# A change to a kernel

A Trainium2 kernel in Tile. Each change is traced through the code before it is run; then its result is given, and at the end why.

## The inputs

From the reference program:

~~~python
D_MODEL = 1024
BATCH = 1
SEQ = 128
DEPTH = 2
DEC_BATCH = 1
DEC_SEQ = 1024
PAST_LEN = 128
GRID_W = 64
BRANCH_W = 512
N_BRANCH = 3
SSM_P = 16
SSM_G = BRANCH_W // SSM_P
SSM_N = 64
N_DIR = 2
FOURIER_GROUPS = 4
FOURIER_C = BRANCH_W // FOURIER_GROUPS
HEAD_DIM = 64
N_HEADS = BRANCH_W // HEAD_DIM
N_KV = 2
KV_GROUP = N_HEADS // N_KV
KV_W = N_KV * HEAD_DIM
Q_BLOCK = 128
ROPE_THETA = 10000.0
EPS = 1e-6
DT_MIN = 1e-3
DT_MAX = 1e-1
SPLITS = (BRANCH_W, 2 * BRANCH_W, 3 * BRANCH_W, 4 * BRANCH_W, 5 * BRANCH_W,
          5 * BRANCH_W + KV_W, 5 * BRANCH_W + 2 * KV_W)
IN_WIDTH = 6 * BRANCH_W + 2 * KV_W
kernel_name = 'hybrid_s5_fnet_gqa_diffusion_step'
~~~

The reference program's inputs, by name, type and shape:

~~~text
x_prompt: float32 [1, 128, 1024]
x_sample: float32 [1, 1024, 1024]
cache_k: float32 [1, 2, 128, 2, 64]
cache_v: float32 [1, 2, 128, 2, 64]
state_ssm: float32 [1, 2, 2, 32, 64, 2]
c: float32 [1, 1024]
c_ctx: float32 [1024]
norm_g: float32 [2, 1024]
ada_w: float32 [2, 1024, 3072]
ada_b: float32 [2, 3072]
w_in: float32 [2, 1024, 3328]
ssm_a_re: float32 [2, 2, 32, 64]
ssm_a_im: float32 [2, 2, 32, 64]
ssm_log_dt: float32 [2, 2, 32]
ssm_b_re: float32 [2, 2, 32, 64, 16]
ssm_b_im: float32 [2, 2, 32, 64, 16]
ssm_c_re: float32 [2, 2, 32, 16, 64]
ssm_c_im: float32 [2, 2, 32, 16, 64]
ssm_d: float32 [2, 512]
glu_w: float32 [2, 512, 1024]
fnet_w: float32 [2, 512, 512]
q_gain: float32 [2, 64]
k_gain: float32 [2, 64]
w_branch: float32 [2, 3, 512, 1024]
merge_w: float32 [2, 1024, 3072]
merge_b: float32 [2, 3072]
w_out: float32 [2, 1024, 1024]
final_g: float32 [1024]
~~~

## The kernel

This version passes the check below. Parts that the changes do not touch are left out, as marked.

~~~python
import math
from contextlib import ExitStack, contextmanager
import numpy as np
import concourse.bass as bass
import concourse.tile as tile
from concourse import mybir
F = mybir.dt.float32
R = mybir.dt.float32r
AF = mybir.ActivationFunctionType
OP = mybir.AluOpType
AX = mybir.AxisListType
PSUM = bass.MemoryType.PSUM
DRAM = bass.MemoryType.DRAM
D = 1024
DEPTH = 2
SP = 128
SL = 1024
NT = SP + SL
BW = 512
KD = D // 128
HD = 64
NH = 8
NG = 32
SP_P = 16
NSTATE = 64
EPS = 1e-6
TS = [(0, 384), (384, 384), (768, 384)]
C_AIN, C_AG, C_FIN, C_FG, C_Q, C_KV, C_CG = 0, 512, 1024, 1536, 2048, 2560, 2816
TWO_PI = 2.0 * math.pi
MAGIC = 12582912.0
def _split12(a):
    a = np.ascontiguousarray(a, np.float32)
    bits = a.view(np.uint32).astype(np.uint64)
    hi = (((bits + 0x7FF + ((bits >> 12) & 1)) >> 12) << 12).astype(np.uint32).view(np.float32)
    return hi, (a - hi).astype(np.float32)
def shape_constants():
# ... lines 37 to 57 left out
    pos = np.concatenate([8 * c + 1, 8 * c + 2, 8 * c + 3, 8 * np.arange(65), 8 * c2 + 4])
    out = np.concatenate([8 * c + 1, 8 * c + 2, 8 * c + 3, 8 * c2, 8 * c2 + 4])
    k["alt"] = np.concatenate([np.where(pos % 2 == 0, sc, -sc), np.round(np.cos(np.pi * out / 2)) * sc]).astype(np.float32)[None]
    row = np.repeat(np.arange(SL // 64), 64).astype(np.float32)
    col = np.tile(np.arange(64), SL // 64).astype(np.float32)
# ... lines 63 to 73 left out
    k["sel"] = np.tile(np.eye(2, dtype=np.float32), (2, 1))
    return k
PACE = (1, 1)
HGB = 3
HELD = 2
NA = 1
QT = 20
def drive(*gens):
    live = [[0.0, g, float(t)] for g, t in gens]
    while live:
        e = min(live, key=lambda x: x[0])
        try:
            e[0] += (next(e[1]) or 1.0) / e[2]
        except StopIteration:
            live.remove(e)
class Program:
    def __init__(self, ctx, tc, I, O, dbg=None):
        self.ctx, self.tc, self.nc, self.I, self.O, self.dbg = ctx, tc, tc.nc, I, O, dbg or {}
        self.perm = ctx.enter_context(tc.tile_pool(name="perm", bufs=1))
        self.ps = ctx.enter_context(tc.tile_pool(name="ps", bufs=1, space=PSUM))
        self.dp = ctx.enter_context(tc.tile_pool(name="dr", bufs=1, space=DRAM))
        self.hh, self.hl = {}, {}
    def sb(self, tag, shape, dtype=F, bufs=1, pool=None):
        return (pool or self.perm).tile(shape, dtype, name=tag, tag=tag, bufs=bufs)
    def jo(self):
        return self.sb("jo", [128, 384], bufs=3)
    def jt(self, src):
        t = self.sb("jt", [128, 384], bufs=3)
        self.dma(t, src)
        return t
    def pst(self, tag, shape=(128, 512), dtype=F):
        return self.ps.tile(list(shape), dtype, name=tag, tag=tag, bufs={"pd": 2, "pt": 2, "pv": 1, "pa": 1}[tag])
    def dma(self, out, in_):
        if in_.dtype == R:
            out, in_ = out.bitcast(F), in_.bitcast(F)
        return self.nc.sync.dma_start(out, in_)
    def debug(self, name, ap, sl=None):
        if name in self.dbg:
            o = self.dbg[name]
            self.dma(o if sl is None else o[sl], ap)
    def act(self, out, in_, func=AF.Copy, bias=None, scale=None, accum=None):
        kw = {}
        if bias is not None:
            kw["bias"] = bias
        if scale is not None:
            kw["scale"] = scale
        if accum is not None:
            kw["accum_out"] = accum
        return self.nc.scalar.activation(out, in_, func, **kw)
    def tt(self, out, a, b, op, e=None):
        return (e or self.nc.vector).tensor_tensor(out=out, in0=a, in1=b, op=op)
    def stt(self, out, a, s, b, op0, op1, e=None, accum=None):
        kw = {} if accum is None else {"accum_out": accum}
        return (e or self.nc.vector).scalar_tensor_tensor(out, a, s, b, op0=op0, op1=op1, **kw)
    def sub_pool(self, out, a, hi):
        return self.tt(out, a, hi.bitcast(F), OP.subtract, e=self.nc.gpsimd)
    def split_sb(self, hi, lo, src):
        self.act(hi, src)
        self.sub_pool(lo, src, hi)
    def split_ps(self, hi, lo, src):
        self.act(hi, src)
        self.tt(lo, src, hi.bitcast(F), OP.subtract)
    def mm3(self, out, w, x, first, last):
        self.mm(out, w[0], x[0], first, False)
        self.mm(out, w[0], x[1], False, False)
        self.mm(out, w[1], x[0], False, last)
    def mm(self, out, w, x, first=True, last=True, **kw):
        return self.nc.tensor.matmul(out, w, x, start=first, stop=last, **kw)
    def tr(self, out, in_, ident=None):
        i = self.ident if ident is None else ident
        n = in_.shape[0]
        return self.nc.tensor.transpose(out, in_, i[:n, :n])
    def setup(self):
        nc, I = self.nc, self.I
# ... lines 148 to 195 left out
        self.xT_d = [self.dp.tile([D, NT], F, name=f"xTd{l}") for l in range(DEPTH)]
    def vec_cols(self, v):
        st = self.sb("fgst", [8, 128], pool=self.xp)
        self.dma(st, v.rearrange("(k p) -> k p", p=128))
        ps = self.pst("pv")
        self.tr(ps[:, :8], st)
        col = self.sb("fg", [128, 8], pool=self.xp)
        self.act(col, ps[:, :8])
        return col
    def wload(self, ap):
        nk = ap.shape[0] // 128
        st = self.sb("wst", [128, 4, 128], bufs=4)
        self.dma(st[:, :nk], ap.rearrange("(k p) n -> p k n", p=128))
        return st, nk
    def wsplit(self, st, nk):
        hi = self.sb("whi", [128, 4, 128], R, bufs=3)
        lo = self.sb("wlo", [128, 4, 128], R, bufs=3)
        self.act(hi[:, :nk], st[:, :nk])
        self.tt(lo[:, :nk], st[:, :nk], hi[:, :nk].bitcast(F), OP.subtract, e=self.nc.gpsimd)
        return hi, lo
    def dense_start(self):
        self.blocks, self.units, self.uload, self.usplit, self.upos = [], [], {}, {}, 0
        self.nl = self.nsplit = 0
    def dense_add(self, blocks):
        for b in blocks:
            b["u"] = []
            for ap in b["w"]:
                b["u"].append(len(self.units))
                self.units.append(ap)
            self.blocks.append(b)
    def dense_ahead(self, u, la=3, sa=1):
        while self.nl < min(len(self.units), u + la + 1):
            self.uload[self.nl] = self.wload(self.units[self.nl])
            self.nl += 1
        while self.nsplit < min(len(self.units), u + sa + 1):
            self.usplit[self.nsplit] = self.wsplit(*self.uload.pop(self.nsplit))
            self.nsplit += 1
# ... lines 233 to 256 left out
    def ada_alloc(self, l):
        if l not in self.mods:
            mod = self.sb(f"mod{l}", [128, 24, 2])
            A = self.sb(f"modA{l}", [128, 8, 2])
            self.mods[l] = dict(mod=mod, A=A, B=mod[:, 0:8], G=mod[:, 16:24])
    def ada_load(self, l, pool, bufs, o, k):
        st = self.sb("aw", [128, 2, 512], bufs=bufs, pool=pool)
        self.dma(st, self.I["ada_w"][l, 256 * k:256 * k + 256, 512 * o:512 * o + 512].rearrange("(a p) n -> p a n", p=128))
        return st
    def ada_first_gen(self, l, pool, parts):
        self.ada_alloc(l)
        units = [(o, k) for o in parts for k in range(4)]
        bufs, ld = 7, {}
        def load(i):
            ld[i] = self.ada_load(l, pool, bufs, *units[i])
            if i % 4 == 3:
                for t in ((3,), (4, 5), (), (6, 7, 8))[i // 4]:
                    self.load_x(t, t + 1)
        for i in range(bufs):
            load(i)
        pa = self.ps.tile([128, 3, 512], F, name="pa", tag="pa", bufs=1)
# ... lines 278 to 294 left out
    def ada_out(self, l, o, pc):
        mod, A = self.mods[l]["mod"], self.mods[l]["A"]
        s = slice(4 * o, 4 * o + 4)
        pcv = pc[:, :8].rearrange("p (m c) -> p m c", c=2)
        self.tt(mod[:, s], pcv, self.fv["ada_b", l][:, s][:, :, None].to_broadcast([128, 4, 2]), OP.add)
        if o in (2, 3):
            g = slice(4 * (o - 2), 4 * (o - 2) + 4)
            self.stt(A[:, g], mod[:, s], 1.0, self.fv["norm_g", l][:, g][:, :, None].to_broadcast([128, 4, 2]), OP.add, OP.mult)
    def ada_side_gen(self, l, pool, parts, bufs=3):
# ... lines 304 to 332 left out
    def load_x(self, t0, t1):
        I = self.I
        if t0 == 0:
            self.xt3 = [self.sb(f"hl{j}", [128, KD, 384]).rearrange("p k n -> p (k n)").rearrange("p (t d) -> p t d", t=3) for j in range(3)]
            self.xtok = [self.xt3[t // 3][:, t % 3] for t in range(9)]
        for t in range(t0, t1):
            src = (I["x_prompt"][0] if t == 0 else I["x_sample"][0]).rearrange("(c s) d -> s c d", s=8)
            self.dma(self.xtok[t], src if t == 0 else src[t - 1])
# ... lines 341 to 359 left out
    def ssq_alloc(self):
        return [self.sb(f"ssq{j}", [128, 384], pool=self.np_) for j in range(3)]
    def ssq_add(self, acc, j, k, x):
        if k == 0:
            self.act(acc[j], x, AF.Square)
        else:
            sq = self.sb("sq", [128, 384], bufs=2, pool=self.np_)
            self.act(sq, x, AF.Square)
            self.tt(acc[j], acc[j], sq, OP.add)
    def rstd_cols(self, ssq, n):
        ms = self.sb("ms", [128, 9], bufs=2)
        self.nc.vector.tensor_scalar(ms[:, :n], ssq, 1.0 / D, EPS, op0=OP.mult, op1=OP.add)
        r = self.sb("rs", [128, 9], bufs=2)
        self.tt(r[:, :n], ms[:, :n], self.half9[:, :n], OP.pow, e=self.nc.gpsimd)
        return r
    def rstd_rows(self, r, bufs=2):
        pb = self.pst("pt")
        for i in range(3):
            self.tr(pb[:, 128 * i:128 * i + 128], r[:, i:i + 1].to_broadcast([128, 128]))
        rb = self.sb("rb", [128, 384], bufs=bufs, pool=self.np_)
        self.act(rb, pb[:, :384])
        return rb
    def rstd_of(self, acc, j):
        ps = self.pst("pv")
        for i in range(3):
            self.mm(ps[:, i:i + 1], acc[j][:, 128 * i:128 * i + 128], self.ones)
        return self.rstd_cols(ps[:, :3], 3)
    def h_tiles(self, js=(0, 1, 2)):
        for j in js:
            self.hh[j] = self.sb(f"hh{j}", [128, KD, 384], R)
            self.hl[j] = self.sb(f"hl{j}", [128, KD, 384], R)
    def h_unit(self, l, j, k, x, rb, tmp):
        A, B = self.mods[l]["A"], self.mods[l]["B"]
        for (o, w, c) in (((0, 128, 0), (128, 256, 1)) if j == 0 else ((0, 384, 1),)):
            q = slice(o, o + w)
            if rb is None:
                self.nc.vector.tensor_scalar(tmp[:, q], x[:, q], A[:, k, c:c + 1], None, op0=OP.mult)
            else:
                self.stt(tmp[:, q], x[:, q], A[:, k, c:c + 1], rb[:, q], OP.mult, OP.mult)
            self.act(self.hh[j][:, k, q], tmp[:, q], AF.Identity, bias=B[:, k, c:c + 1])
            self.stt(self.hl[j][:, k, q], tmp[:, q], B[:, k, c:c + 1], self.hh[j][:, k, q].bitcast(F), OP.add, OP.subtract)
    def xr_tile(self):
        return self.sb("xr", [128, 384], bufs=3, pool=self.np_)
    def h_gen(self, l, xT, acc, js):
        yield 4000
        for j in js:
            self.h_tiles((j,))
            r = self.rstd_of(acc, j)
            yield 4000
            rb = self.rstd_rows(r)
            for k in range(KD):
                self.h_unit(l, j, k, xT[:, k, 384 * j:384 * j + 384], rb, self.xr_tile())
                yield 900
    def rb_first(self, ssq, j):
        c = slice(3 * j, 3 * j + 3)
        self.tt(ssq[:, 0, c], ssq[:, 0, c], ssq[:, 1, c], OP.add)
        self.rb[j] = self.rstd_rows(self.rstd_cols(ssq[:, 0, c], 3), 3)
    def xr_first(self, xT, k):
        self.tt(self.xr0[:, k], xT[:, k, 0:384], self.rb[0], OP.mult)
    def h_first(self, xT, j, k):
        if j == 0:
            self.h_unit(0, j, k, self.xr0[:, k], None, self.xr_tile())
        else:
            self.h_unit(0, j, k, xT[:, k, 384 * j:384 * j + 384], self.rb[j], self.xr_tile())
    def rhs_h(self, k, j):
        return self.hh[j][:, k], self.hl[j][:, k]
    def colblk(self, w, c0, b, nk=8):
        return [w[512 * u:512 * u + 512, c0 + 128 * b:c0 + 128 * b + 128] for u in range(nk // 4)]
    def dma_rows(self, d, b, j, t, store):
        r = slice(128 * b, 128 * b + 128)
        if not isinstance(d, tuple):
            parts = [(d[r, 384 * j:384 * j + 384], t)]
        elif j == 0:
            parts = [(d[0][r], t[:, 0:128]), (d[1][r, 0:256], t[:, 128:384])]
        else:
            parts = [(d[1][r, 384 * j - 128:384 * j + 256], t)]
        for m, v in parts:
            self.dma(*((m, v) if store else (v, m)))
    def store_blocks(self, w, c0, nb, dst, func, rhs=None, nk=8):
        out = []
        for b in range(nb):
            def evac(j, ps, b=b):
                o = self.jo()
                self.act(o, ps, func)
                self.dma_rows(dst, b, j, o, True)
            out.append(dict(w=self.colblk(w, c0, b, nk), nk=nk, rhs=rhs or self.rhs_h, evac=evac))
        return out
    def ssm_setup_gen(self, l):
        nc, I, P = self.nc, self.I, self.gp
        V = nc.vector
        S = {}
        def small(n, shape=(128, 32), tmp=True):
            return self.sb("sst_" + n if tmp else "ss_" + n, list(shape), pool=P if tmp else self.ep if n == "EB" else self.sp)
        lam = {}
# ... lines 454 to 480 left out
        c1 = float(np.float32(6.28125))
# ... lines 482 to 502 left out
        def cmul(orr, oi, ar, ai, br, bi, n):
            self.tt(t1[:, :n], ar, br, OP.mult)
            self.tt(t2[:, :n], ai, bi, OP.mult)
            self.tt(orr, t1[:, :n], t2[:, :n], OP.subtract)
            self.tt(t1[:, :n], ar, bi, OP.mult)
            self.tt(t2[:, :n], ai, br, OP.mult)
            self.tt(oi, t1[:, :n], t2[:, :n], OP.add)
        for m in (1, 2, 4):
            bc = lambda r: pw[:, r, m:m + 1].to_broadcast([128, m, 32])
            cmul(pw[:, 0, m + 1:2 * m + 1], pw[:, 1, m + 1:2 * m + 1], pw[:, 0, 1:m + 1], pw[:, 1, 1:m + 1], bc(0), bc(1), m)
        S["AR"], S["AI"] = small("AR", (128, 2, 32), False), small("AI", (128, 2, 32), False)
        for r in range(2):
            self.act(S["AR"][:, r], pw[:, 0, 8])
        self.act(S["AI"][:, 0], pw[:, 1, 8], scale=-1.0)
        self.act(S["AI"][:, 1], pw[:, 1, 8])
        S["EB"], S["EC"] = small("EB", (128, 2, 32, 8), False), small("EC", (128, 2, 32, 8), False)
        pT = pw.rearrange("p r k g -> p r g k")
        for r in range(2):
# ... lines 521 to 538 left out
        self.tt(qi, qi, den, OP.mult)
        S["B"] = small("B", (128, 33, 2, 16), False)
        V.memset(S["B"][:, 32], 0.0)
        b = {}
# ... lines 543 to 556 left out
        for nm, sgn in (("re", 1.0), ("im", -1.0)):
            S["C" + nm] = small("C" + nm, (128, 32, 16), False)
            for o in range(4):
                t = self.sb("ss_c", [128, 2, 64], bufs=2, pool=P)
# ... lines 561 to 564 left out
                yield 110
        S["D"] = small("D", (128, 8), False)
        V.memset(S["D"], 0.0)
        for qd in range(4):
            self.dma(S["D"][32 * qd:32 * qd + 16], I["ssm_d"][l].rearrange("(i q p) -> q p i", q=4, p=16)[qd])
        self.S = S
        yield 100
    def u_load(self, a_d, o):
        U = self.sb("ssU", [128, 8, 145], bufs=2, pool=self.gp)
        self.nc.vector.memset(U[:, :, 16:17], 0.0)
        r = slice(128 * o, 128 * o + 128)
        self.dma(U[:, :, 0:16], a_d[0][r].rearrange("(g p) (s c) -> (p s) g c", p=16, s=8))
        self.dma(U[:, :, 17:145], a_d[1][r].rearrange("(g p) (s c) -> (p s) g c", p=16, s=8))
        return U
    def outer(self, a, b, c, d, g0, x):
        e4 = lambda x: x[:, g0:g0 + 4][:, :, None, :].to_broadcast([128, 4, 16, 8])
        f4 = lambda x: x[:, g0:g0 + 4, :, None].to_broadcast([128, 4, 16, 8])
        y = self.sb("ss_o2", [128, 4, 16, 8], bufs=1, pool=self.gp)
        self.tt(x, e4(a), f4(b), OP.mult)
        self.tt(y, e4(c), f4(d), OP.mult, e=self.nc.gpsimd)
        return y
    def state_gen(self, l, a_d):
        nc, S = self.nc, self.S
# ... lines 588 to 592 left out
        for i in range(8):
            g0 = 4 * i
            if i % 2 == 0 and i // 2 + 1 < 4:
                Us[i // 2 + 1] = self.u_load(a_d, i // 2 + 1)
            xr, xi = (self.sb("ss_o" + r, [128, 4, 16, 8], bufs=1, pool=self.gp) for r in "ri")
# ... lines 598 to 601 left out
            BA = self.sb("ss_BA", [128, 2, 4, 128], bufs=1, pool=self.gp)
# ... lines 603 to 608 left out
            U = Us[i // 2]
            for q in range(4):
                g = g0 + q
                ps = self.pst("pv") if q % 2 else self.ps.tile([128, 3, 512], F, name="pa", tag="pa", bufs=1)[:, 0]
                for r in range(2):
                    self.mm(ps[:, 145 * r:145 * r + 145], BA[:, r, q], U[:, g % 8])
                pr = ps[:, :290].rearrange("p (r c) -> p r c", r=2)
                self.act(H[0:64, :, g, 1:146], pr[0:64])
# ... lines 617 to 621 left out
    def scan_gen(self, l):
        S, H = self.S, self.H
        for k in range(128):
            n = 2 if k < 16 else 1
            if n == 2:
                cur, nxt = H[:, :, :, k:k + 18:17], H[:, :, :, k + 1:k + 19:17]
                AR = S["AR"][:, :, :, None].to_broadcast([128, 2, 32, 2])
                AI = S["AI"][:, :, :, None].to_broadcast([128, 2, 32, 2])
            else:
                cur, nxt = H[:, :, :, k + 17:k + 18], H[:, :, :, k + 18:k + 19]
                AR, AI = S["AR"][:, :, :, None], S["AI"][:, :, :, None]
# ... lines 633 to 640 left out
    def finals(self, l):
        H = self.H
        fin = self.sb("ss_fin", [128, 2, 32], pool=self.gp)
        self.tc.keep_in_program_order(self.nc.vector.tensor_copy(fin, H[:, :, :, 16]))
        o = self.sb("qk_sq", [32, 2, 64, 2], pool=self.gp)
        for r in range(2):
            ps = self.pst("pv")
            self.tr(ps[:32, :128], fin[:, r])
            self.act(o[:, :, :, r], ps[:32, :128].rearrange("g (d n) -> g d n", d=2))
        self.dma(self.O[4][0, l].rearrange("d g n r -> g d n r"), o)
    def ssm_out_gen(self, l, a_d, y_d):
        nc, S, H = self.nc, self.S, self.H
        tp_d = self.dp.tile([8, 128, 8, 128], F, name=f"tpd{l}")
        Er, Ei = S["EC"][:, 0], S["EC"][:, 1]
        Cr, Cn = S["Cre"], S["Cim"]
        CK = self.sb("ss_CK", [128, 2, 4, 15, 16], pool=self.gp)
# ... lines 657 to 660 left out
        def coef_gen(i):
# ... lines 662 to 664 left out
            CA = self.sb("ss_CA", [128, 2, 4, 16, 8], bufs=3, pool=self.gp)
            ca[i] = CA
            for r, (a, b, op) in enumerate(((Cr, Cn, OP.add), (Cn, Cr, OP.subtract))):
                y = self.sb("ss_o2", [128, 4, 16, 8], bufs=1, pool=self.gp)
                self.tt(CA[:, r], e4(Er), f4(a), OP.mult)
# ... lines 670 to 677 left out
        def toeplitz(i):
            ps = self.pst("pt")
            Bf = S["B"].rearrange("p g r c -> p (g r c)")
            for r in range(2):
                for q in range(4):
                    c0 = (4 * i + q) * 32 + 16 * r
                    self.mm(ps[32 * q:32 * q + 32, :240], Bf[:, c0:c0 + 32],
                            CK[:, r, q].rearrange("p j c -> p (j c)"), r == 0, r == 1, tile_position=(0, 32 * q))
            KV = self.sb("ss_KV", [128, 240], bufs=2, pool=self.gp)
            self.act(KV[:, 0:112], ps[:, 0:112])
# ... lines 688 to 692 left out
            T = self.sb("ss_TP", [128, 4, 16, 8], bufs=2, pool=self.gp)
# ... lines 694 to 696 left out
        def turned(g):
            t = self.sb("ss_Hg", [128, 2, 145], bufs=HGB, pool=self.gp)
            nc.vector.tensor_copy(t[0:64], H[0:64, :, g, 0:145])
            nc.vector.tensor_copy(t[64:128, :, 16:145], H[64:128, :, g, 145:16:-1])
            nc.vector.tensor_copy(t[64:128, :, 0:16], H[64:128, :, g, 15::-1])
            hg[g] = t
        def out_gen(i):
# ... lines 704 to 706 left out
            Y = self.Ys
            for q in range(4):
# ... lines 709 to 711 left out
                if q % 2 == 0:
                    pp = self.pst("pv") if q else self.ps.tile([128, 3, 512], F, name="pa", tag="pa", bufs=1)[:, 0]
                ps = pp[:, 145 * (q % 2):145 * (q % 2) + 145]
                h = hg.pop(g)
                self.mm(ps, tp[i][:, q].rearrange("p c t -> p (c t)"), U[i // 2][:, g % 8], True, False)
                for r_ in range(2):
                    self.mm(ps, ca[i][:, r_, q].rearrange("p c t -> p (c t)"), h[:, r_], False, r_ == 1)
                if q % 2:
                    self.act(Y[:, g % 8 - 1:g % 8 + 1], pp[:, :290].rearrange("p (a c) -> p a c", a=2), AF.Gelu_apprx_tanh)
# ... lines 721 to 724 left out
        for x in range(10):
            if 1 <= x < 9:
                toeplitz(x - 1)
            if x == 1:
                for g in range(HGB - 1):
                    turned(g)
            if x < 8 and x % 2 == 0:
                U[x // 2] = self.u_load(a_d, x // 2)
            cg = coef_gen(x) if x < 8 else iter(())
# ... lines 734 to 740 left out
    def qkv_tables(self, l):
        nc, I, P = self.nc, self.I, self.gp
# ... lines 743 to 746 left out
        CG = self.sb("qk_CG", [128, 2, 8, 64], pool=P)
        SG = self.sb("qk_SG", [128, 2, 8, 64], pool=P)
# ... lines 749 to 757 left out
    def qkv_gen(self, l, qs_d, k_d, v_d, halves):
        nc, I, P = self.nc, self.I, self.gp
        w = I["w_in"][l]
        g, CG, SG = self.qkt
        for half in halves:
            W = [[self.sb(f"qkW{u}{p}", [128, 4, 384], R, pool=P) for p in range(2)] for u in range(2)]
            def load(half, i):
                st = self.sb("jt", [128, 384], bufs=3)
                c0 = C_Q + 384 * (1 - half)
                self.dma(st, w[128 * i:128 * i + 128, c0:c0 + 384])
                self.qld.append(st)
            if half == 0:
# ... lines 770 to 772 left out
            for i in range(8):
                st = self.qld.pop(0)
                hi, lo = W[i // 4][0][:, i % 4], W[i // 4][1][:, i % 4]
                self.act(hi, st)
                self.tt(lo, st, hi.bitcast(F), OP.subtract, e=nc.gpsimd if i % 3 == 1 else None)
                if i + 3 < 8:
                    load(half, i + 3)
# ... lines 780 to 785 left out
            def post(t, ps):
                sq = self.sb("qk_j", [128, 64], bufs=1, pool=P)
                ss = self.sb("qk_ss", [128, 8], bufs=2, pool=P)
                for h in range(nh):
                    self.act(sq, ps[:, 64 * h:64 * h + 64], AF.Square, accum=ss[:, h:h + 1])
                nc.vector.tensor_scalar(ss[:, :nh], ss[:, :nh], 1.0 / HD, EPS, op0=OP.mult, op1=OP.add)
                rs = self.sb("qk_rs", [128, 8], bufs=2, pool=P)
                self.tt(rs[:, :nh], ss[:, :nh], self.half[:, :nh], OP.pow, e=nc.gpsimd)
                return rs
            def post2(t, ps, rs):
# ... lines 796 to 830 left out
                def tail():
                    if t % 3 == 0:
                        self.qpa = self.ps.tile([128, 3, 512], R, name="pa", tag="pa", bufs=1)
# ... lines 834 to 841 left out
                    for h in range(0, nq, 4):
                        m = min(4, nq - h)
                        qo = self.sb("qk_qo", [128, 4, 128], R, bufs=2, pool=self.qp)
                        self.act(qo[:, :m], bank(h)[:, :128 * m].bitcast(F).rearrange("p (h n) -> p h n", n=128))
                        self.dma(qs_d[hq0 + h:hq0 + h + m, :, 128 * t:128 * t + 128].rearrange("h p n -> p h n"), qo[:, :m])
                return tail
            held = {}
            for t in range(10 if half else 12):
                if t == 7 and half == 0:
                    for i in range(3):
                        load(1, i)
# ... lines 853 to 878 left out
    def qtail_gen(self):
        for t in sorted(self.qtails):
            yield 1000
            self.qtails[t]()
    def v_split(self, vf, t, v_d):
        vv = self.sb("qk_vv", [128, 2, 2, 64], R, bufs=2, pool=self.gp)
        v3 = vf.rearrange("p (k e) -> p k e", e=64)
        self.act(vv[:, :, 0], v3)
        self.tt(vv[:, :, 1], v3, vv[:, :, 0].bitcast(F), OP.subtract)
        self.dma(v_d[:, :, t].rearrange("k p c -> p k c"), vv.rearrange("p k a e -> p k (a e)"))
    def k_split(self, k3, t, k_d):
        P = self.gp
# ... lines 891 to 894 left out
        def tail(pT):
            for a in range(2):
                for kv in range(2):
                    self.tr(pT[:, 128 * (2 * kv + a):128 * (2 * kv + a) + 128], kk[:, a, kv].rearrange("p u e -> p (u e)"), self.identr)
            def out():
                ko = self.sb("qk_qo", [128, 4, 128], R, bufs=2, pool=self.qp)
                self.act(ko, pT.bitcast(F).rearrange("p (h n) -> p h n", n=128))
                self.dma(k_d[:, :, :, 128 * t:128 * t + 128].rearrange("k a p n -> p (k a) n"), ko)
            return out
        return tail
    def fnet_tables(self):
        self.dftl = [self.sb(f"fn_t{i}", [128, 4, 256], R, pool=self.gp) for i in range(4)]
        for i in range(4):
            self.nc.gpsimd.dma_start(self.dftl[i], self.I["dft_l"][i])
        self.dftc = self.sb("dftc", [128, 256], pool=self.gp)
        self.dma(self.dftc, self.I["dft_c"])
        self.dftp = self.sb("dftp", [128, 256], pool=self.gp)
        self.dma(self.dftp, self.I["dft_p"])
        self.alt = self.sb("fn_alt", [128, 1025], pool=self.gp)
        self.dma(self.alt, self.I["alt"].to_broadcast([128, 1025]))
    def fnet_gen(self, l, f_d, zf):
        nc, P = self.nc, self.gp
        V = nc.vector
        def load(g):
            X = self.sb("fn_X", [128, NT], bufs=3, pool=P)
            self.dma(X, f_d[128 * g:128 * g + 128, :])
            return X
        def sums(X):
            EO = self.sb("fn_EO", [128, 1028], bufs=2, pool=P)
            E, O = EO[:, 0:514], EO[:, 514:1028]
            for T, op in ((E, OP.add), (O, OP.subtract)):
                self.tt(T[:, 0:384], X[:, 256:640], X[:, 1151:767:-1], op)
                self.tt(T[:, 385:448], X[:, 129:192], X[:, 255:192:-1], op)
                self.tt(T[:, 449:513], X[:, 640:704], X[:, 767:703:-1], op)
            self.act(E[:, 384:449:64], X[:, 128:193:64])
            V.memset(O[:, 384:449:64], 0.0)
            scr = self.sb("fn_r", [128, 513], bufs=1, pool=P)
            self.stt(scr, E[:, 0:513], 1.0, self.alt[:, 0:513], OP.mult, OP.mult, accum=E[:, 513:514])
            return E, O
        def parities(E, O):
            GF = self.sb("fn_G", [128, 4, 256], bufs=2, pool=P)
            for a, T in ((0, E), (1, O)):
                t4 = T[:, 0:384].rearrange("p (s h c) -> p s h c", s=3, h=2)
                lo = bass.AP(tensor=T.tensor, offset=T.offset + 384, ap=[list(T.ap[0]), [65, 2], [1, 32]])
                hi = bass.AP(tensor=T.tensor, offset=T.offset + 448, ap=[list(T.ap[0]), [64, 2], [-1, 32]])
                for par in range(2):
                    self.tt(GF[:, 2 * a + par, 0:192].rearrange("p (s c) -> p s c", s=3), t4[:, :, 0], t4[:, :, 1],
                            OP.subtract if par else OP.add)
                    self.tt(GF[:, 2 * a + par, 192:256].rearrange("p (s c) -> p s c", s=2), lo, hi,
                            OP.subtract if par != a else OP.add)
            V.tensor_copy(GF[:, 3, 192:193], O[:, 416:417])
# ... lines 946 to 951 left out
        for g in range(4):
            X, E, GF = nX, nE, nG
            if g < 3:
                nX = load(g + 1)
            AB = self.sb("fn_AB", [128, 2, 8, 128], R, bufs=1, pool=P)
            for a in range(2):
                ps = self.pst("pt")
                for k in range(4):
                    self.mm(ps[:, 128 * k:128 * k + 128], GF[:, 2 * a + k // 2, 128 * (k % 2):128 * (k % 2) + 128], self.dftc[:, 128 * a:128 * a + 128])
                p3 = ps.rearrange("p (k n) -> p k n", n=128)
                self.split_ps(AB[:, 0, 4 * a:4 * a + 4], AB[:, 1, 4 * a:4 * a + 4], p3)
                yield 2 * 218
            p2 = self.pst("pv")
            self.mm(p2[:, 0:2], self.dftc[:, 0:128], E[:, 416:514:97])
            self.mm(p2[:, 128:384], X[:, 0:128], self.dftc)
            c2 = self.sb("fn_c2", [128, 2], bufs=2, pool=P)
            self.act(c2, p2[:, 0:2])
# ... lines 969 to 973 left out
            pq = self.ps.tile([128, 3, 512], F, name="pa", tag="pa", bufs=1)
# ... lines 975 to 982 left out
            for a in range(2):
                self.mm(pq[:, 2, 0:128], ABp[:, 128 * a:128 * a + 128], self.dftp[:, 128 * a:128 * a + 128], a == 0, a == 1)
            Z = self.sb("fn_X", [128, NT], bufs=3, pool=P)
            Q = self.sb("fn_Q", [128, 512], bufs=1, pool=P)
# ... lines 987 to 1000 left out
            self.debug(f"Z{l}", Z, slice(128 * g, 128 * g + 128))
            yield 600
    def softmax(self, src, n, P):
        nc, G = self.nc, self.gp
        mx = self.sb("at_mx", [128, 4], bufs=4, pool=G)
        m3 = len(src.shape) == 3
        nc.vector.tensor_reduce(out=mx[:, 0:1], in_=src, axis=AX.XY if m3 else AX.X, op=OP.max, negate=True)
        dst = P[:, :n].rearrange("p (a b) -> p a b", a=3) if m3 else P[:, :n]
        self.act(dst, src, AF.Exp, bias=mx[:, 0:1], accum=mx[:, 1:2])
        nc.vector.reciprocal(mx[:, 2:3], mx[:, 1:2])
        nc.vector.tensor_scalar(P[:, :n], P[:, :n], mx[:, 2:3], None, op0=OP.mult)
    def pv_out(self, pv, n, dst):
        t = self.sb("at_t", [64, 256], bufs=1, pool=self.gp)
        self.act(t[:, :n], pv[64:128, :n])
        self.tt(dst, pv[0:64, :n], t[:, :n], OP.add)
    def attn_gen(self, l, qs_d, k_d, v_d, sgc_d, zc_d):
        nc, G = self.nc, self.gp
        KV, Q, Y, PT = {}, {}, {}, {}
        def load_k(kv):
            KV["k", kv] = self.sb("at_K", [128, 2, 1152], R, pool=G)
            for a in range(2):
                for c in range(0, 1152, 576):
                    self.dma(KV["k", kv][:, a, c:c + 576], k_d[kv, a, :, 128 + c:704 + c])
                    yield 1
        def load_v(kv):
            KV["v", kv] = self.sb("at_V", [128, 9, 128], R, pool=G)
            for c0, c1 in ((0, 5), (5, 9)):
                self.dma(KV["v", kv][:, c0:c1], v_d[kv, :, 1 + c0:1 + c1])
                yield 1
        def load_q(h):
            Q[h] = self.sb("at_Q", [128, SL], R, bufs=2, pool=G)
            for c in (0, 512):
                self.dma(Q[h][:, c:c + 512], qs_d[h, :, SP + c:SP + c + 512])
                yield 1
        def scores(i):
            h, s = i
            K = KV["k", h // 4]
            ps = self.ps.tile([128, 3, 512], F, name="pa", tag="pa", bufs=1)
            for j in range(3):
                for a in range(2):
                    self.mm(ps[:, j, :384], Q[h][:, 128 * s:128 + 128 * s], K[:, a, 384 * j:384 + 384 * j], a == 0, a == 1)
            P = self.sb("at_P", [128, 1152], bufs=2, pool=G)
            self.softmax(ps[:, :, :384], 1152, P)
            return P
        def trans(i, P):
            h, s = i
            if s % 2 == 0:
                PT[h, s // 2] = [self.sb(f"at_PT{a}", [128, 9, 256], R, pool=G) for a in range(2)]
            T = PT[h, s // 2]
            c = 128 * (s % 2)
            for b in range(0, 9, 3):
                pt = self.pst("pv" if b == 6 else "pt")
                for k in range(3):
                    self.tr(pt[:, 128 * k:128 * k + 128], P[:, 128 * (b + k):128 * (b + k) + 128])
                self.split_ps(T[0][:, b:b + 3, c:c + 128], T[1][:, b:b + 3, c:c + 128], pt[:, :384].rearrange("p (k n) -> p k n", n=128))
        def pvm(h, p):
            T = PT.pop((h, p))
            Vt = KV["v", h // 4]
            pv = self.pst("pv")
            n = 0
            for a in range(2):
                for k in range(9):
                    self.mm(pv[:, :256], Vt[:, k], T[a][:, k], n == 0, n == 17)
                    n += 1
            self.pv_out(pv, 256, Y[h // 2][64 * (h % 2):64 * (h % 2) + 64, 256 * p:256 + 256 * p])
        def prompt():
            kp = self.sb("at_Kp", [128, 2, 2, 128], R, pool=G)
            self.dma(kp, k_d[:, :, :, 0:SP].rearrange("k a p n -> p (k a) n"))
            qp = self.sb("at_Q", [128, SL], R, bufs=2, pool=G)
            self.dma(qp.rearrange("p (h n) -> p h n", h=NH), qs_d[:, :, 0:SP].rearrange("h p n -> p h n"))
            vp = self.sb("at_Vp", [128, 2, 128], R, pool=G)
            self.dma(vp, v_d[:, :, 0].rearrange("k p c -> p k c"))
            sg = self.sb("at_Yp", [128, 4, 128], bufs=2, pool=G)
            self.dma(sg, sgc_d[:, 0:SP].rearrange("(b p) n -> p b n", p=128))
            yield 5
            k, q = load_k(0), load_q(0)
            yield from self.some(k, 2)
            ps = self.ps.tile([128, 3, 512], F, name="pa", tag="pa", bufs=1)
            for h in range(NH):
                for a in range(2):
                    self.mm(ps[:, h // 4, 128 * (h % 4):128 * (h % 4) + 128], qp[:, 128 * h:128 * h + 128], kp[:, h // 4, a], a == 0, a == 1)
            src = ps[:, 0:2].rearrange("p a (h n) -> p (a h) n", n=128)
            mx = self.sb("at_mp", [128, 3, NH], pool=G)
            nc.vector.tensor_reduce(out=mx[:, 0], in_=src, axis=AX.X, op=OP.max, negate=True)
            P = self.sb("at_P", [128, 1152], bufs=2, pool=G)
            P3 = P[:, 0:SL].rearrange("p (h n) -> p h n", n=128)
            for h in range(NH):
                self.act(P3[:, h], src[:, h], AF.Exp, bias=mx[:, 0, h:h + 1], accum=mx[:, 1, h:h + 1])
            nc.vector.reciprocal(mx[:, 2], mx[:, 1])
            self.tt(P3, P3, mx[:, 2][:, :, None].to_broadcast([128, NH, 128]), OP.mult)
            yield from k
            yield from q
            yield from step(0)
            v = load_v(0)
            T = [self.sb(f"at_PT{a}", [128, 9, 256], R, pool=G).rearrange("p k n -> p (k n)") for a in range(2)]
            for q in range(2):
                pt = self.pst("pt")
                for k in range(4):
                    self.tr(pt[:, 128 * k:128 * k + 128], P3[:, 4 * q + k])
                c = slice(512 * q, 512 * q + 512)
                self.split_ps(T[0][:, c], T[1][:, c], pt)
            yield from v
            y = self.sb("at_Yp", [128, 4, 128], bufs=2, pool=G)
            for q in range(2):
                pv = self.pst("pv")
                for a in range(2):
                    self.mm(pv, vp[:, q], T[a][:, 512 * q:512 * q + 512], a == 0, a == 1)
                for u in range(2):
                    t = self.sb("at_t", [64, 256], bufs=1, pool=G)
                    self.act(t, pv[64:128, 256 * u:256 * u + 256])
                    for e in range(2):
                        self.tt(y[64 * e:64 * e + 64, 2 * q + u], pv[0:64, 256 * u + 128 * e:256 * u + 128 * e + 128], t[:, 128 * e:128 * e + 128], OP.add)
            self.tt(y, y, sg, OP.mult)
            self.dma(zc_d[:, 0:SP].rearrange("(b p) n -> p b n", p=128), y)
        def finish(hb):
            y = Y.pop(hb)
            for c0, c1 in ((128, 384), (384, 768), (768, 1152)):
                w = c1 - c0
                sg = self.sb("jt", [128, 384], bufs=3)
                self.dma(sg[:, :w], sgc_d[128 * hb:128 * hb + 128, c0:c1])
                z = self.jo()
                self.tt(z[:, :w], y[:, c0 - 128:c1 - 128], sg[:, :w], OP.mult)
                self.dma(zc_d[128 * hb:128 * hb + 128, c0:c1], z[:, :w])
        items = [(h, s) for h in range(NH) for s in range(8)]
        n = len(items)
        Ps = {}
        def step(x):
            if x < n:
                h, s = items[x]
                if x == 32:
                    self.run_all(load_k(1))
                if x == 34:
                    self.run_all(load_v(1))
                if s == 2 and h % 2 == 0:
                    Y[h // 2] = self.sb("at_Y", [128, SL], bufs=1, pool=G)
                if s == 2 and h + 1 < NH:
                    self.run_all(load_q(h + 1))
                Ps[x] = scores(items[x])
            if 1 <= x <= n:
                trans(items[x - 1], Ps.pop(x - 1))
            yield PACE[x % 2]
            if x >= 2 and x % 2 == 0:
                h, s = items[x - 2]
                pvm(h, s // 2)
                if h % 2 == 1 and s == 6:
                    finish(h // 2)
        yield from prompt()
        for x in range(1, n + 1):
            yield from step(x)
    def zload_gen(self, z_d, zf, dve=True, held=0):
        ld = []
        def split():
            j, b, t = ld.pop(0)
            s = slice(384 * j, 384 * j + 384)
            self.act(zf[:, 0, b, s], t)
            self.tt(zf[:, 1, b, s], t, zf[:, 0, b, s].bitcast(F), OP.subtract, e=None if dve else self.nc.gpsimd)
        for j in range(3):
            for b in range(4):
                t = self.sb(("jt", "jo")[b % 2], [128, 384], bufs=3)
                self.dma_rows(z_d, b, j, t, False)
                ld.append((j, b, t))
                if held == 0:
# ... lines 1163 to 1171 left out
    def zload_landed(self, z_d, zf, tag):
        ts = []
        for j in range(3):
            for b in range(4):
                t = self.sb(tag, [128, 384], bufs=12, pool=self.gp)
                self.dma_rows(z_d, b, j, t, False)
                ts.append((j, b, t))
        for _ in range(3):
            yield 1
        for i, (j, b, t) in enumerate(ts):
            s = slice(384 * j, 384 * j + 384)
            self.act(zf[:, 0, b, s], t)
# ... lines 1184 to 1187 left out
    def pool(self, attr, l, sfx=""):
        with self.tc.tile_pool(name=f"{attr}{sfx}{l}", bufs=1) as p:
            setattr(self, attr, p)
            yield
    def run_all(self, g):
        for _ in g:
            pass
    def some(self, g, n):
        for _ in range(n):
            yield next(g)
    def beside(self, a, b, n):
        for _ in a:
            yield from self.some(b, n)
        yield from b
    def run_some(self, g, n):
        for _ in range(n):
            next(g, None)
    def open_ssm(self, l):
        self.spool, self.epool = ExitStack(), ExitStack()
        self.spool.enter_context(self.pool("sp", l))
        self.epool.enter_context(self.pool("ep", l))
    def layer(self, l, cs):
        nc, I = self.nc, self.I
        w_in = I["w_in"][l]
        dt_ = lambda n, shape, ty=F: self.dp.tile(list(shape), ty, name=f"{n}{l}")
        f_d, za_d, zb_d, zc_d = (dt_(n, (512, NT)) for n in ("fd", "zad", "zbd", "zcd"))
        a_d, y_d = ((dt_(n + "p", (512, SP)), dt_(n + "l", (512, SL))) for n in ("ad", "yd"))
        sg_d = [dt_(f"sgd{i}_", (512, NT)) for i in range(3)]
        qs_d = dt_("qsd", (8, 128, NT), R)
        k_d = dt_("kd", (2, 2, 128, 1280), R)
        v_d = dt_("vd", (2, 128, 10, 128), R)
        t_d = [dt_(f"td{i}_", (D, NT)) for i in range(2)]
        self.dense_start()
        def zrhs(zf):
            return lambda k, j: (zf()[:, 0, k, 384 * j:384 * j + 384], zf()[:, 1, k, 384 * j:384 * j + 384])
        zt = {}
        def rows(d, b, j):
            return d[128 * b:128 * b + 128, 384 * j:384 * j + 384]
        def th_tile(tag="th", bufs=3):
            return self.sb(tag, [128, 384], bufs=bufs, pool=self.gp)
        def glu_blocks():
            out = []
            for b in range(4):
                th = {}
                def evb(j, ps, th=th):
                    th[j] = th_tile()
                    self.act(th[j], ps, AF.Tanh, scale=0.5)
                def eva(j, ps, b=b, th=th):
                    sg = self.jt(rows(sg_d[0], b, j))
                    o = self.jo()
                    self.stt(o, th.pop(j), 1.0, ps, OP.add, OP.mult)
                    self.stt(o, o, 0.5, sg, OP.mult, OP.mult)
                    self.dma(rows(za_d, b, j), o)
# ... lines 1241 to 1244 left out
        def fw_blocks():
            out = []
            for b in range(4):
                sg = {}
                def pre(b=b, sg=sg):
                    for j in range(3):
                        sg[j] = self.jt(rows(sg_d[1], b, j))
                def ev(j, ps, b=b, sg=sg):
                    o = self.jo()
                    self.tt(o, ps, sg.pop(j), OP.mult)
                    self.dma(rows(zb_d, b, j), o)
                out.append(dict(w=self.colblk(I["fnet_w"][l], 0, b, 4), nk=4, rhs=zrhs(lambda: zt["f"]), evac=ev, pre=pre))
            return out
        def gate_block(n, b, th):
            def ev(j, ps):
                t = self.jo() if "d" in th else th_tile("thc", 24) if n == 2 else th_tile()
                self.act(t, ps, AF.Tanh, bias=self.hmb[l][:, 8 * n + b:8 * n + b + 1], scale=0.5)
                if "d" in th:
                    self.dma(rows(th["d"], b, j), t)
                else:
                    th[j] = t
            return dict(w=self.colblk(I["merge_w"][l], 1024 * n, b), nk=8, rhs=self.rhs_h, evac=ev)
        def proj_block(n, b, th, key):
            def ev(j, ps):
                if n == 1:
                    t = th_tile()
                    self.dma(t, rows(th["d"], b, j))
                else:
                    t = self.jt(rows(th["d"], b, j)) if "d" in th else th.pop(j)
                pt = self.jt(rows(t_d[n - 1], b, j)) if n > 0 else None
                o = self.jo()
                self.stt(o, t, 1.0, ps, OP.add, OP.mult)
                if n > 0:
                    self.tt(o, o, pt, OP.add)
                if n < 2:
                    self.dma(rows(t_d[n], b, j), o)
                else:
                    self.act(self.mh[j][:, b], o, scale=0.5)
                    self.stt(self.ml[j][:, b], o, 0.5, self.mh[j][:, b].bitcast(F), OP.mult, OP.subtract)
            return dict(w=self.colblk(I["w_branch"][l, n], 0, b, 4), nk=4, rhs=zrhs(lambda: zt[key]), evac=ev)
# ... lines 1285 to 1287 left out
        G = self.mods[l]["G"]
        nx = {}
        def out_blocks(js):
            out = []
            for b in range(8):
                def ev(j, ps, b=b):
                    xo = nx["x"]
                    xi = self.jt(rows(self.xT_d[l], b, j))
                    for (o, w, c) in (((0, 128, 0), (128, 256, 1)) if j == 0 else ((0, 384, 1),)):
                        s = slice(384 * j + o, 384 * j + o + w)
                        self.stt(xo[:, b, s], ps[:, o:o + w], G[:, b, c:c + 1], xi[:, o:o + w], OP.mult, OP.add)
                    s = slice(384 * j, 384 * j + 384)
                    self.ssq_add(nx["acc"], j, b, xo[:, b, s])
                    if l + 1 == DEPTH:
                        self.act(xo[:, b, s], xo[:, b, s], AF.Identity, scale=self.fgain[:, b:b + 1])
                        if j == 2:
                            if b == 0:
                                pa = self.ps.tile([128, 3, 512], F, name="pa", tag="pa", bufs=1)
                                self.tail = [[pa[:, i]] for i in range(3)]
                            elif b == 4:
                                for i, tag in enumerate(("pt", "pt", "pv")):
                                    self.tail[i].append(self.pst(tag))
                            for i in range(3):
                                self.tr(self.tail[i][b // 4][:, 128 * (b % 4):128 * (b % 4) + 128], xo[:, b, 768 + 128 * i:896 + 128 * i])
                    if j == js[-1] and l + 1 < DEPTH:
                        s = slice(384 * js[0], 384 * j + 384)
                        self.dma(self.xT_d[l + 1][128 * b:128 * b + 128, s], xo[:, b, s])
# ... lines 1315 to 1336 left out
        with self.spool:
# ... lines 1338 to 1348 left out
            with self.pool("qp", l):
                with self.pool("gp", l, "q"):
                    self.qkt = self.qkv_tables(l)
                    def qkv():
                        yield from self.qkv_gen(l, qs_d, k_d, v_d, (0,))
                        yield from self.qkv_gen(l, qs_d, k_d, v_d, (1,))
                    q = qkv()
                    self.run_some(q, 8)
# ... lines 1357 to 1370 left out
        with self.pool("gp", l, "a"):
            def merges():
                yield from self.dense(5)
                zt["a"] = self.sb("A1", [128, 2, 4, NT], R)
                yield from self.beside(self.zload_gen(za_d, zt["a"], False, HELD), self.dense(1), NA)
                yield from self.dense(8)
                zt["b"] = self.sb("A1", [128, 2, 4, NT], R)
                yield from self.beside(self.zload_gen(zb_d, zt["b"], False, 2), self.dense(1), 1)
                yield from self.dense(8)
            m = merges()
            for k in self.attn_gen(l, qs_d, k_d, v_d, sg_d[2], zc_d):
                self.run_some(m, k)
            run(m)
# ... lines 1384 to 1396 left out
        self.np_ = cs.enter_context(self.tc.tile_pool(name=f"np{l}", bufs=1))
        if l + 1 == DEPTH:
            self.xp = cs.enter_context(self.tc.tile_pool(name="xp2", bufs=1))
# ... lines 1400 to 1412 left out
        for nm, dd in (("ad", a_d), ("yd", y_d), ("fd", f_d), ("zad", za_d), ("zbd", zb_d), ("zcd", zc_d), ("sgd0", sg_d[0]), ("td1", t_d[1])):
            if isinstance(dd, tuple):
                self.debug(f"{nm}{l}", dd[0], (slice(None), slice(0, SP)))
                self.debug(f"{nm}{l}", dd[1], (slice(None), slice(SP, NT)))
            else:
                self.debug(f"{nm}{l}", dd)
        return nx["x"], nx["acc"]
    def final_gen(self, xT, acc, js):
# ... lines 1421 to 1423 left out
        for j in js:
            ps = self.pst("pd" if j == 2 else "pv")
            for i in range(3):
                self.mm(ps[:, i:i + 1], acc[j][:, 128 * i:128 * i + 128], self.ones)
            r = self.rstd_cols(ps[:, :3], 3)
            yield 2000
# ... lines 1430 to 1446 left out
    def run(self):
        self.open_ssm(0)
        with ExitStack() as cs:
            self.np_ = cs.enter_context(self.tc.tile_pool(name="np", bufs=1))
            self.xp = cs.enter_context(self.tc.tile_pool(name="xp", bufs=1))
# ... lines 1452 to 1497 left out
_INS = ["x_prompt", "x_sample", "cache_k", "cache_v", "state_ssm", "c", "c_ctx", "norm_g", "ada_w", "ada_b", "w_in",
        "ssm_a_re", "ssm_a_im", "ssm_log_dt", "ssm_b_re", "ssm_b_im", "ssm_c_re", "ssm_c_im", "ssm_d", "glu_w", "fnet_w",
        "q_gain", "k_gain", "w_branch", "merge_w", "merge_b", "w_out", "final_g"]
_OUTS = [(1, 128, 1024), (1, 1024, 1024), (1, 2, 128, 2, 64), (1, 2, 128, 2, 64), (1, 2, 2, 32, 64, 2)]
def kernel(**inputs):
    import concourse.bacc as bacc
    from concourse.bass_utils import run_bass_kernel_spmd
    nc = bacc.Bacc("TRN2", target_bir_lowering=False, num_devices=1)
    arrays, I = {}, {}
    named = [(n, np.ascontiguousarray(inputs[n])) for n in _INS]
    named += [("k_" + n, np.ascontiguousarray(a, np.float32)) for n, a in shape_constants().items()]
    for n, a in named:
        arrays[f"in_{n}_dram"] = a
        I[n.removeprefix("k_") if n.startswith("k_") and n not in _INS else n] = nc.dram_tensor(
            f"in_{n}_dram", a.shape, mybir.dt.from_np(a.dtype), kind="ExternalInput").ap()
    O = [nc.dram_tensor(f"out_{i}_dram", s, F, kind="ExternalOutput").ap() for i, s in enumerate(_OUTS)]
# ... lines 1514 to 1518 left out
~~~

## The check

Each version is built for the chip and then run in the instruction-level simulator with its race detector on. The run must end, and the outputs must be finite and agree with the reference within bounds. A version can fail by a data race, a semaphore race, a deadlock, NaN or inf, wrong values, a read of memory that it has not written, or a refusal by the build. The simulator fills memory that was never written with NaN and refuses most reads of bytes that still belong to an earlier tile. Tile gives a tile its slot at its first write; tiles of one tag take their slots in the order in which the code first writes them, while other ready work may be reordered; a deadlock over slots is found when the kernel is built. The race detector takes semaphore waits and drains, with what follows from them, as order. Queue order serves between TensorE's matmuls and transposes, except in the row-tile case below; on another engine it does not order a compute instruction's write after an earlier compute instruction's read, whatever the distance. It also counts as data races, when nothing orders them, two engines on one PSUM bank and 32-partition quadrant, reads included; two matmuls from different row tiles of one tiling mode into one bank and quadrant; and two Pool instructions in which different Q7 cores both read or both write the same 16 partitions, the cores being counted from each operand's start partition. A wait on an engine's compute instruction covers its earlier compute instructions. Most reads of SBUF or PSUM bytes last written under another tensor's name are refused, padding included.

## Change 1, to the kernel above

~~~diff
--- before.py
+++ after.py
@@ -1010,7 +1010,7 @@
         nc.vector.reciprocal(mx[:, 2:3], mx[:, 1:2])
         nc.vector.tensor_scalar(P[:, :n], P[:, :n], mx[:, 2:3], None, op0=OP.mult)
     def pv_out(self, pv, n, dst):
-        t = self.sb("at_t", [64, 256], bufs=1, pool=self.gp)
+        t = self.sb("at_t", [128, 256], bufs=1, pool=self.gp)[0:64]
         self.act(t[:, :n], pv[64:128, :n])
         self.tt(dst, pv[0:64, :n], t[:, :n], OP.add)
     def attn_gen(self, l, qs_d, k_d, v_d, sgc_d, zc_d):
@@ -1032,13 +1032,20 @@
             for c in (0, 512):
                 self.dma(Q[h][:, c:c + 512], qs_d[h, :, SP + c:SP + c + 512])
                 yield 1
+        def load_q2(h, i):
+            Q[h, i] = self.sb("at_Q2", [128, 512], R, bufs=2, pool=G)
+            self.dma(Q[h, i][64:128], qs_d[h, 0:64, SP + 512 * i:SP + 512 * i + 512])
         def scores(i):
             h, s = i
             K = KV["k", h // 4]
             ps = self.ps.tile([128, 3, 512], F, name="pa", tag="pa", bufs=1)
             for j in range(3):
-                for a in range(2):
-                    self.mm(ps[:, j, :384], Q[h][:, 128 * s:128 + 128 * s], K[:, a, 384 * j:384 + 384 * j], a == 0, a == 1)
+                self.mm(ps[:, j, :384], Q[h][:, 128 * s:128 + 128 * s], K[:, 0, 384 * j:384 + 384 * j], True, False)
+            Q2, c = Q[h, s // 4], 128 * (s % 4)
+            lo = (Q[h][0:64, 128 * s:128 + 128 * s], K[0:64, 1], (0, 0))
+            hi = (Q2[64:128, c:c + 128], K[64:128, 1], (64, 0))
+            for j, c0, c1, (w, k, pos) in ((0, 0, 384, lo), (1, 0, 384, hi), (2, 0, 192, lo), (2, 192, 384, hi)):
+                self.mm(ps[:, j, c0:c1], w, k[:, 384 * j + c0:384 * j + c1], False, True, tile_position=pos)
             P = self.sb("at_P", [128, 1152], bufs=2, pool=G)
             self.softmax(ps[:, :, :384], 1152, P)
             return P
@@ -1068,7 +1075,7 @@
             self.dma(kp, k_d[:, :, :, 0:SP].rearrange("k a p n -> p (k a) n"))
             qp = self.sb("at_Q", [128, SL], R, bufs=2, pool=G)
             self.dma(qp.rearrange("p (h n) -> p h n", h=NH), qs_d[:, :, 0:SP].rearrange("h p n -> p h n"))
-            vp = self.sb("at_Vp", [128, 2, 128], R, pool=G)
+            vp = self.sb("at_t", [128, 256], pool=G).rearrange("p (k c) -> p k c", k=2).bitcast(R)
             self.dma(vp, v_d[:, :, 0].rearrange("k p c -> p k c"))
             sg = self.sb("at_Yp", [128, 4, 128], bufs=2, pool=G)
             self.dma(sg, sgc_d[:, 0:SP].rearrange("(b p) n -> p b n", p=128))
@@ -1090,6 +1097,7 @@
             self.tt(P3, P3, mx[:, 2][:, :, None].to_broadcast([128, NH, 128]), OP.mult)
             yield from k
             yield from q
+            load_q2(0, 0)
             yield from step(0)
             v = load_v(0)
             T = [self.sb(f"at_PT{a}", [128, 9, 256], R, pool=G).rearrange("p k n -> p (k n)") for a in range(2)]
@@ -1106,7 +1114,7 @@
                 for a in range(2):
                     self.mm(pv, vp[:, q], T[a][:, 512 * q:512 * q + 512], a == 0, a == 1)
                 for u in range(2):
-                    t = self.sb("at_t", [64, 256], bufs=1, pool=G)
+                    t = self.sb("jo", [128, 384], bufs=3)[0:64, 0:256]
                     self.act(t, pv[64:128, 256 * u:256 * u + 256])
                     for e in range(2):
                         self.tt(y[64 * e:64 * e + 64, 2 * q + u], pv[0:64, 256 * u + 128 * e:256 * u + 128 * e + 128], t[:, 128 * e:128 * e + 128], OP.add)
@@ -1135,6 +1143,10 @@
                     Y[h // 2] = self.sb("at_Y", [128, SL], bufs=1, pool=G)
                 if s == 2 and h + 1 < NH:
                     self.run_all(load_q(h + 1))
+                if x > 0 and s == 5 and h + 1 < NH:
+                    load_q2(h + 1, 0)
+                if x > 0 and s == 1:
+                    load_q2(h, 1)
                 Ps[x] = scores(items[x])
             if 1 <= x <= n:
                 trans(items[x - 1], Ps.pop(x - 1))
@@ -1267,7 +1279,7 @@
         def proj_block(n, b, th, key):
             def ev(j, ps):
                 if n == 1:
-                    t = th_tile()
+                    t = th_tile(bufs=2)
                     self.dma(t, rows(th["d"], b, j))
                 else:
                     t = self.jt(rows(th["d"], b, j)) if "d" in th else th.pop(j)
~~~

### Trace

1. The hunks, in order.
- `pv_out`: tag `at_t` grows from [64, 256] to [128, 256], and the view is `[0:64]`. Bytes per partition stay at 1024.
- `load_q2`: a new tag `at_Q2`, [128, 512] R, bufs=2, in pool G. One DMA writes partitions 64:128 from `qs_d[h, 0:64, ...]`.
- `scores`: three full matmuls with start=True into `pa` banks 0 to 2. Then four 64-row matmuls with start=False, at tile positions (0,0) and (64,0).
- `vp` moves from tag `at_Vp` to tag `at_t` (bufs=1) and is bitcast to R.
- `load_q2(0, 0)` is added before `step(0)`.
- The prompt's `t` moves from `at_t` to `jo` (perm pool, bufs=3), view `[0:64, 0:256]`.
- `step`: `load_q2(h + 1, 0)` at s == 5 and `load_q2(h, 1)` at s == 1.
- `proj_block`: `th_tile(bufs=2)` for n == 1.

2. PSUM banks in `scores`. `ps` is [128, 3, 512] fp32, so `ps[:, j]` is 2 KiB per partition, one bank for each j. The stationary operand of each new matmul has 128 columns: `Q[h][0:64, 128 * s:128 + 128 * s]` and `Q2[64:128, c:c + 128]`. Each output therefore spans partitions 0 to 127, all four quadrants. The new loop issues:
- m1: bank 0, columns 0:384, rows 0:64, position (0,0).
- m2: bank 1, columns 0:384, rows 64:128, position (64,0).
- m3: bank 2, columns 0:192, position (0,0).
- m4: bank 2, columns 192:384, position (64,0).

Do two different row tiles write one bank and quadrant? m1 and m2 are in different banks, as are m2 and m3. m3 and m4 both write `ps[:, 2, ...]`, which is bank 2 on all four quadrants. Both contract over 64 rows with 128 columns, so they share one tiling mode, and their row tiles are 0 and 64.

3. Is anything ordering m3 before m4? They are consecutive `self.mm` calls of one loop, with no instruction between them. Their columns are disjoint, so there is no byte overlap. Both write one tile `ps`, and Tile gives two TensorE instructions on one bank only queue order. The check does not accept queue order across row tiles of one tiling mode in one bank and quadrant.

m4 does depend on the `at_Q2` DMA. That wait follows from SP and the DMA, and nothing in it follows from m3, since the load is issued before `scores`. m2 reads the same `Q2` columns and has already consumed that wait.

The Trainium skill, "PSUM — Partial Sum Buffer", states that different row tiles may not access one bank at the same time, that software has to synchronise them, and that a different address in the same bank and quadrant still collides. The disjoint columns 0:192 and 192:384 therefore give no protection. The pair is unordered on every call of `scores`, first at x = 0 inside `prompt` of layer 0. This is a data race.

4. The three full matmuls against m1 to m4. They use the full 128-row array, a different tiling mode from the 64-row ones, so they are not the counted pair. Written-bits: start=True on `ps[:, j, :384]` clears bank j and sets the bits of columns 0:384. m1 to m4 carry start=False and accumulate there. m3 and m4 together cover 0:384 of bank 2 once. The `start` flags are right.

5. Operand legality. For `lo`, weights and `K[0:64, 1]` both start at partition 0, with position (0,0). For `hi`, `Q2[64:128]` and `K[64:128, 1]` both start at 64, with position (64,0). The output starts at partition 0, column tile 0. The Trainium skill, "TensorE: Matmul & The Clock Gate", requires the tile position to match the operands' start partitions, and here it does. The largest key index is 384·2 + 384 = 1152, the size of the K tile's last dimension. Whether float32r is accepted with a row tile, the Trainium skill does not say.

6. `at_Q2` writes and reads, two slots.
- `Q[0, 0]` is loaded in `prompt` before `step(0)`. It is read at s = 0 to 3 with c = 0, 128, 256, 384.
- At x = 1 (s = 1) `Q[0, 1]` takes the second slot. It is read at s = 4 to 7.
- At x = 5 `Q[1, 0]` needs a slot. `Q[0, 0]` was last read at x = 3, so its slot is free.
- At x = 9 `Q[1, 1]` is loaded, after the last read of `Q[0, 1]` at x = 7.
- For h = 7, `Q[7, 0]` loads at x = 53 and `Q[7, 1]` at x = 57. At x = 61, `h + 1 < NH` is false.

Only `Q2[64:128]` is read, and the DMA writes exactly those partitions. The source columns end at 128 + 512 + 512 = 1152 = NT. The tuple keys `Q[h, i]` do not clash with `Q[h]`. No slot cycle and no unwritten read arises from these lines.

7. Values. The old second matmul contracted all 128 rows of Q with `K[:, 1]`. The new one contracts only Q rows 0:64 with one half of `K[:, 1]`. `k_split` transposes `kk[:, a, kv]` as "(u e)", two halves of 64. The lines that fill `kk` and the Q layout in `post2` are left out, so the size of the dropped term cannot be formed from the printed code.

8. `vp` on tag `at_t`, one slot. It is written by the DMA at the start of `prompt` and read by `self.mm(pv, vp[:, q], ...)` for q = 0, 1. The prompt's `t` no longer uses `at_t`, which removes the cycle where `t` would need the slot while `vp[:, 1]` is still unread. The next `at_t` tile is in `pv_out`, first reached at x = 2 through `pvm`. That is after `prompt` ends, since only `step(0)` runs inside it. The shape [128, 256] rearranged to [128, 2, 128] matches `v_d[:, :, 0]` as "p k c". `dma` bitcasts both sides to F. In `pv_out`, `act` writes `t[:, :n]` before `tt` reads it.

9. `jo` in the prompt. Each `t` is written by `act` and read by two `tt` calls with no yield between them, so it holds one slot briefly. Whether `zload_gen` holds `jo` tiles at that moment depends on left-out lines. The prompt yields 5 and then small counts, while `merges` begins with `dense(5)`. A slot cycle is not shown.

10. `th_tile(bufs=2)`. In the attention pool the tile is written by DMA and read by the `stt` in the same `ev`, so two slots suffice. Other uses of tag `th` with bufs=3 in that same pool depend on the left-out block lists. Space per partition: `at_Q2` adds 2 × 2048 = 4096 bytes, `at_Vp` frees 1024, and `th` frees 1536 if bufs=2 governs. The net growth is 1536 bytes. The pool total cannot be formed from the printed lines.

11. Weighing. The m3 and m4 pair in bank 2 is a conflict across row tiles on every schedule and on every call of `scores`. It is met at the first `scores` call, long before outputs are compared. A refusal for space or for operand form would come earlier, but no printed line shows one, and the growth is small. The value question of step 7 would surface only at the end. The forecast is a data race on PSUM bank 2 of `pa`.

Verdict before the run: it fails with a data race (chance of passing: 6 in 100).

### Result

The version failed with a data race.

~~~text
PsumBankConflict: PSUM bank conflict (core 0): PE WRITE(pa_8136) and the earlier PE WRITE(pa_8136) both use PSUM bank 5, partitions 0-31, and nothing orders them: the earlier instruction is PE instruction #3947 and engine PE is only synchronized with PE instructions through #3917. PSUM collision: two Tensor Engine matmuls from different row tiles (stationary operands at SBUF partitions 0 and 64, tiling mode 64x128) write the same PSUM bank quadrant (partitions 0-127 and 0-127) without ordering. The PE array runs different row tiles of one tiling mode concurrently; on trn2 this is NRT error 1004 (PSUM_COLLISION) at 4 or more fp32 columns per matmul and silently wrong sums at 1-2 columns.
Prior Instruction I-8142 :  PE Matmult out=[dt.float32@pa_8136_set+1024:[[1536, 128], [1, 192]]] in=[dt.float32r@at_K_7977_set+1920:[[2304, 64], [1, 192]], dt.float32r@at_Q_8087_set:[[1024, 64], [1, 128]]] start_tensor_calc=False stop_tensor_calc=True tile_size=(64, 128) tile_position=(0, 0) 
Current Instruction I-8143 :  PE Matmult out=[dt.float32@pa_8136_set+1216:[[1536, 128], [1, 192]]] in=[dt.float32r@at_K_7977_set+149568:[[2304, 64], [1, 192]], dt.float32r@at_Q2_8134_set+32768:[[512, 64], [1, 128]]] start_tensor_calc=False stop_tensor_calc=True tile_size=(64, 128) tile_position=(64, 0)  update:S[PE_49]+=7
~~~

## Trying a fix

Step 3 found this pair: I-8142 at `pa_8136_set+1024` and I-8143 at +1216, both in PSUM bank 5, bank 2 of `pa`, from row tiles 0 and 64. The repair must give each bank one row tile; issuing that bank whole from `lo` needs no added wait.

~~~diff
--- before.py
+++ after.py
@@ -1045,5 +1045,5 @@
             lo = (Q[h][0:64, 128 * s:128 + 128 * s], K[0:64, 1], (0, 0))
             hi = (Q2[64:128, c:c + 128], K[64:128, 1], (64, 0))
-            for j, c0, c1, (w, k, pos) in ((0, 0, 384, lo), (1, 0, 384, hi), (2, 0, 192, lo), (2, 192, 384, hi)):
+            for j, c0, c1, (w, k, pos) in ((0, 0, 384, lo), (1, 0, 384, hi), (2, 0, 384, lo)):
                 self.mm(ps[:, j, c0:c1], w, k[:, 384 * j + c0:384 * j + c1], False, True, tile_position=pos)
             P = self.sb("at_P", [128, 1152], bufs=2, pool=G)
~~~

Banks 0 and 2 now take 64-row matmuls only from row tile 0, and bank 1 only from row tile 64. The key columns 768:1152 are still covered once, and slots and space do not change. The remaining risk is a fault hidden until now: values, if the two halves of `K[:, 1]` differ, or a later conflict. The failing version passed the build, so refusals are unlikely, and a pass is expected. Chance of passing: 87 in 100.

The patched version passed the check.

The run confirms that no reported fault remains with one row tile per bank of `pa`; the patched version was not run on a chip. The patch cures the fault and adds no wait. It gives up the split of bank 2 between row tiles: `lo` now takes 768 columns and `hi` 384, against 576 each. Issuing the whole of bank 2 from `hi` would also separate the row tiles. One row tile per bank was therefore not the only repair of the data race, as the word "must" in the try suggests: a wait that orders the second matmul after the first would also remove that race. What the try said of values rested on lines left out.

## Why change 1 failed

The rule comes from the message and agrees with the Trainium skill, "PSUM — Partial Sum Buffer": different row tiles of one tiling mode may not write one bank and quadrant at once. Before the change these lines of `scores` issued only 128-row matmuls, so queue order sufficed. A chip would be harmed: with 192 columns per matmul, above the threshold of 4, the skill and the message both give error 1004 (chip not run).

The trace in hindsight. Steps 2 and 3 decided it and hold. The result settles the doubts of steps 5, 9 and 10: the build accepted float32r operands under a row tile, found space, and found no slot cycle. Step 7 rested on left-out lines of `k_split` and `post2`. The patched version keeps the same `lo` and `hi` operands, so the 64-row contraction stays within the check's bounds in the simulator; whether it is exact is not shown. Steps 9 and 10 also rested on left-out lines. The trace named no second fault, and the run of the patched version showed none.

To carry over. When a change splits a matmul into row tiles with `tile_position`, list the PSUM bank and partitions each one writes. Two row tiles of one tiling mode in the same bank and quadrant collide even on disjoint columns, and TensorE queue order does not separate them. Separate banks, or a wait that orders one after the other, do.
